# A change to a kernel

A Trainium2 kernel in Tile. Each change is traced through the code before it is run; then its result is given, and at the end why.

## The inputs

From the reference program:

~~~python
D_MODEL = 1024
BATCH = 1
SEQ = 512
DEPTH = 2
GRID_W = 64
CTX_LEN = 256
BRANCH_W = 512
NA_HEADS = 8
NA_DH = BRANCH_W // NA_HEADS
NA_WIN_R = 8
NA_WIN_C = 16
DA_HEADS = 4
DA_DH = 64
DA_VD = 2 * DA_DH
DA_QK = DA_HEADS * 2 * DA_DH
GM_GROUPS = 4
GM_CHUNK = 128
GM_GW = BRANCH_W // GM_GROUPS
N_BRANCH = 3
N_EXPERTS = 16
EC_CAPACITY = 2
EXPERT_FF = 1024
Q_BLOCK = 128
ROPE_THETA = 10000.0
ROPE_AXIS = DA_DH // 2
N_MOD = 6
EPS = 1e-6
KV_SIZES = (BRANCH_W, BRANCH_W, DA_QK, DA_HEADS * DA_VD)
Q_SIZES = (BRANCH_W, DA_QK, BRANCH_W, BRANCH_W, N_BRANCH * D_MODEL)
KV_COLS = sum(KV_SIZES)
PROJ_COLS = KV_COLS + sum(Q_SIZES)
kernel_name = "hybrid_na_diff_gmlp_ec_block"
_drawn_inputs = setup_inputs
def setup_inputs(seed: int = 0) -> dict:
    key = jax.random.key(seed)
    ks = jax.random.split(key, 32)
    f32 = jnp.float32
    def nrm(k, shape, scale):
        return jax.random.normal(k, shape, f32) * scale
    D = D_MODEL
    return {
        "x": nrm(ks[0], (BATCH, SEQ, D), 1.0),
        "c": nrm(ks[1], (BATCH, D), 1.0),
        "ctx": nrm(ks[2], (BATCH, CTX_LEN, D), 1.0),
        "c_ctx": nrm(ks[3], (D,), 1.0),
        "w_ada": nrm(ks[4], (DEPTH, D, N_MOD * D), 0.5 * D ** -0.5),
        "b_ada": nrm(ks[5], (DEPTH, N_MOD * D), 0.02),
        "g_norm1": 1.0 + nrm(ks[6], (DEPTH, D), 0.05),
        "g_norm2": 1.0 + nrm(ks[7], (DEPTH, D), 0.05),
        "w_in": nrm(ks[8], (DEPTH, D, PROJ_COLS), D ** -0.5),
        "na_rpb": nrm(ks[9], (DEPTH, NA_HEADS, 2 * NA_WIN_R - 1, 2 * NA_WIN_C - 1), 0.1),
        "da_lam_q1": nrm(ks[10], (DEPTH, DA_DH), 0.1),
        "da_lam_k1": nrm(ks[11], (DEPTH, DA_DH), 0.1),
        "da_lam_q2": nrm(ks[12], (DEPTH, DA_DH), 0.1),
        "da_lam_k2": nrm(ks[13], (DEPTH, DA_DH), 0.1),
        "da_subln_g": 1.0 + nrm(ks[14], (DEPTH, DA_VD), 0.05),
        "gm_ln_g": 1.0 + nrm(ks[15], (DEPTH, BRANCH_W), 0.05),
        "gm_ln_b": nrm(ks[16], (DEPTH, BRANCH_W), 0.02),
        "gm_w_s": nrm(ks[17], (DEPTH, GM_GROUPS, GM_CHUNK, GM_CHUNK), GM_CHUNK ** -0.5),
        "gm_b_s": 1.0 + nrm(ks[18], (DEPTH, GM_GROUPS, GM_CHUNK), 0.1),
        "w_branch": nrm(ks[19], (DEPTH, N_BRANCH, BRANCH_W, D), BRANCH_W ** -0.5),
        "w_out": nrm(ks[20], (DEPTH, D, D), D ** -0.5),
        "w_router": nrm(ks[21], (DEPTH, D, N_EXPERTS), D ** -0.5),
        "w_e1": nrm(ks[22], (DEPTH, N_EXPERTS, D, EXPERT_FF), D ** -0.5),
        "w_e3": nrm(ks[23], (DEPTH, N_EXPERTS, D, EXPERT_FF), D ** -0.5),
        "w_e2": nrm(ks[24], (DEPTH, N_EXPERTS, EXPERT_FF, D), EXPERT_FF ** -0.5),
        "g_final": 1.0 + nrm(ks[25], (D,), 0.05),
    }
def setup_inputs(seed=0):
    import zlib
    import numpy as np
    out = dict(_drawn_inputs(seed))
    spreads = {}
    factors = {'g_norm1': 2.838,
     'g_norm2': 3.796,
     'na_rpb': 8.0,
     'da_lam_q1': 6.356,
     'da_lam_k1': 8.0,
     'da_lam_q2': 25.567,
     'da_lam_k2': 3.178,
     'da_subln_g': 5.892,
     'gm_ln_g': 5.93,
     'gm_ln_b': 8.0,
     'gm_b_s': 3.165}
    for name, (base, spread) in spreads.items():
        noise = np.random.default_rng([zlib.crc32(name.encode()), seed]).standard_normal(out[name].shape)
        drawn = base * np.exp(spread * noise) if base else spread * noise
        out[name] = jnp.asarray(drawn.astype(out[name].dtype))
    for name, factor in factors.items():
        out[name] = (out[name] * factor).astype(out[name].dtype)
    return out
~~~

## The kernel

This version passes the check below. Parts that the changes do not touch are left out, as marked.

~~~python
import math
from contextlib import ExitStack
import numpy as np
import concourse.bass as bass
import concourse.tile as tile
from concourse import mybir
from concourse.masks import make_identity
F32 = mybir.dt.float32
F32R = mybir.dt.float32r
BF16 = mybir.dt.bfloat16
I32 = mybir.dt.int32
U32 = mybir.dt.uint32
AF = mybir.ActivationFunctionType
ALU = mybir.AluOpType
AX = mybir.AxisListType
PSUM = bass.MemoryType.PSUM
DRAM = bass.MemoryType.DRAM
P = 128
D = 1024
KD = D // P
NLAT = 512
NCTX = 256
DEPTH = 2
NEXP = 16
FF = 1024
CAPL = 2 * NLAT // NEXP
CAPC = 2 * NCTX // NEXP
BW = 512
EPS = 1e-6
NEG = -1e30
GRID = 64
KSTART = (0, 128, 256, None)
def fr(ap):
    return ap.bitcast(F32)
class Ctx:
    def __init__(self, **kw):
        self.__dict__.update(kw)
class Filler:
    def __init__(self, side, dense, sparse):
        self.q, self.side, self.ended, self.us = [], list(side), set(), 0.0
        self.dense, self.sparse = 1.0 / dense, 1.0 / sparse
        self.rate = self.dense
        self.left, self.pumps, self.carry = 0.0, 1, 0.0
    def push(self, name, gen, us=0.0):
        self.q.append((name, gen))
        self.left += us
    def plan(self, us, pumps):
        self.left, self.pumps, self.carry = us, pumps, 0.0
    def step(self):
# ... lines 50 to 52 left out
        except StopIteration:
            self.q.pop(0)
            self.ended.add(name)
            return 0.0
        self.us += us * self.rate
        self.left -= us
        while self.side and self.us >= 1.0:
            self.us -= 1.0
            self.side.pop(0)()
        return us
    def finish(self, name):
        while name not in self.ended:
            self.step()
    def run(self, us):
        while us > 0 and self.q:
            us -= self.step()
    def pump(self):
        self.carry += max(self.left, 0.0) / max(self.pumps, 1)
        self.pumps -= 1
        self.rate = self.sparse
        while self.carry > 0 and self.q:
            self.carry -= self.step()
        self.rate = self.dense
    def done(self):
        assert not self.q
        while self.side:
            self.side.pop(0)()
def interleave(a, b):
    gens = [a, b]
    while gens:
        for g in list(gens):
            try:
                yield next(g)
            except StopIteration:
                gens.remove(g)
class Trunk:
    def __init__(self, tc, es, t):
        self.tc, self.nc, self.t = tc, tc.nc, t
        self.sb = es.enter_context(tc.tile_pool(name="sb", bufs=1))
        self.ps = es.enter_context(tc.tile_pool(name="ps", bufs=1, space=PSUM))
        self.dr = es.enter_context(tc.tile_pool(name="dr", bufs=1, space=DRAM))
        self.uid = 0
        self.early = {}
    BUFS = {"h": 12, "m": 4, "y": 4, "v": 4, "k3": 4, "q": 2, "tg": 3, "w2": 4, "e": 4, "raw": 5, "w": 6, "st": 24, "tk": 8}
    def tl(self, shape, dt, tag):
        self.uid += 1
        return self.sb.tile(shape, dt, tag=tag, bufs=self.BUFS[tag], name=f"{tag}_{self.uid}")
    def const(self, shape, dt, name):
        return self.sb.tile(shape, dt, tag=name, bufs=1, name=name)
    def p1(self, shape):
        self.uid += 1
        return self.ps.tile(shape, F32, tag="p1", bufs=4, name=f"p1_{self.uid}")
    def p2(self, shape):
        self.uid += 1
        return self.ps.tile(shape, F32, tag="p2", bufs=2, name=f"p2_{self.uid}")
    def st(self, w=1):
        return self.tl([P, w], F32, "st")
    def dram(self, shape, name):
        return self.dr.tile(shape, F32, tag=name, bufs=1, name=name)
    def load_w(self, key, tag="raw"):
        raw = self.tl([P, 1024], F32, tag)
        src = self.t[key[0]]
        for i in key[1:]:
            src = src[i]
        self.nc.sync.dma_start(raw, src)
        return raw
    def split_w(self, raw):
        nc = self.nc
        hi = self.tl([P, 1024], F32R, "w")
        nc.scalar.copy(hi, fr(raw))
        lo = self.tl([P, 1024], F32R, "w")
        nc.vector.tensor_sub(lo, fr(raw), fr(hi))
        return hi, lo
    def wchunk(self, *key):
        raw = self.early.pop(key, None)
        return self.split_w(self.load_w(key) if raw is None else raw)
    def rstd(self, ss, n):
        nc = self.nc
        v = self.st()
        nc.vector.tensor_scalar(v, ss, 1.0 / n, EPS, op0=ALU.mult, op1=ALU.add)
        r = self.st()
        nc.gpsimd.tensor_tensor(out=r, in0=v, in1=self.mhalf, op=ALU.pow)
        return r
    def row_bcast(self, cols, tag="tg"):
        nc = self.nc
        ps = self.p2([P, D])
        for k in range(KD):
            nc.tensor.transpose(ps[:, k * P:(k + 1) * P], cols[:, k:k + 1].to_broadcast([P, P]), self.ident)
        out = self.tl([P, D], F32, tag)
        nc.scalar.copy(out, ps)
        return out
    def setup(self):
        nc, t = self.nc, self.t
        self.ident = self.const([P, P], F32, "ident")
        make_identity(nc, self.ident)
        self.mhalf = self.const([P, 1], F32, "mhalf")
        nc.vector.memset(self.mhalf, -0.5)
        craw = self.st(2 * KD)
        nc.sync.dma_start(craw, t["ccT"])
        self.cs = self.const([P, KD, 2], F32, "cs")
        nc.scalar.activation(self.cs.rearrange("p k v -> p (k v)"), craw, AF.Silu)
        self.cb = [self.row_bcast(self.cs[:, :, v], "raw") for v in range(2)]
        self.bada = self.const([P, DEPTH, 48], F32, "bada")
        nc.scalar.dma_start(self.bada, t["b_ada"])
        self.gn = self.const([P, 2, DEPTH, KD], F32, "gn")
        nc.scalar.dma_start(self.gn, t["g_norm"])
        self.mod = {}
        for key, w in ((("lat", 0), 48), (("ctx", 0), 48), (("lat", 1), 48), (("ctx", 1), 16)):
            self.mod[key] = self.const([P, w], F32, f"mod{key[0]}{key[1]}")
        self.x1d = [self.dram([NLAT + NCTX, D], "x1a"), self.dram([NLAT, D], "x1b")]
        self.h2d = [self.dram([NLAT + NCTX, D], "h2a"), self.dram([NLAT, D], "h2b")]
        self.kd = {br: self.dram([4, P, 2, NCTX], f"kd{br}") for br in "ab"}
        self.vd = {br: self.dram([2, P, BW], f"vd{br}") for br in "ab"}
        self.gate = self.const([96, NEXP], F32, "gate")
        self.idx = self.const([96, NEXP], I32, "idx")
    def lam_setup(self):
        nc, t = self.nc, self.t
        self.subg = self.const([P, DEPTH], F32, "subg")
        nc.scalar.dma_start(self.subg, t["subln_g"])
        lamv = self.tl([P, DEPTH, 4, 64], F32, "w2")
        nc.scalar.dma_start(lamv, t["lamv"].partition_broadcast(P))
        self.neglam = self.const([P, DEPTH], F32, "neglam")
        for l in range(DEPTH):
            lam_init = 0.8 - 0.6 * math.exp(-0.3 * l)
            dots = self.st(2)
            dump = self.tl([P, 64], F32, "w2")
            for i in range(2):
                nc.vector.scalar_tensor_tensor(
                    out=dump, in0=lamv[:, l, 2 * i, :], scalar=1.0, in1=lamv[:, l, 2 * i + 1, :],
                    op0=ALU.mult, op1=ALU.mult, accum_out=dots[:, i:i + 1])
            ex = self.st(2)
            nc.scalar.activation(ex, dots, AF.Exp)
# ... lines 185 to 188 left out
    def ada_first(self):
        nc, t = self.nc, self.t
        acc = self.p2([2, D])
        xps = []
        for k in range(KD):
            self.ada_tile(0, k, "v")
            raw = self.load_w(("w_ada0", k), "m")
            for q in range(2):
                nc.tensor.matmul(acc[:, q * 512:(q + 1) * 512], lhsT=self.cs[:, k, :],
                                 rhs=fr(raw)[:, q * 512:(q + 1) * 512], start=(k == 0), stop=(k == KD - 1))
            if k == 1:
                xn = self.load_norm(t["ctx"], 0, 2, "y")
            if k == 5:
                xps = [self.xpose(xn, NCTX, d, 2) for d in range(0, KD, 2)]
        rows = self.tl([2, D], F32, "e")
        nc.scalar.copy(rows[:, :512], acc[:, :512])
        nc.vector.tensor_copy(rows[:, 512:], acc[:, 512:])
        tp = self.p2([P, 8, 2])
        for j in range(8):
            nc.tensor.transpose(tp[:, j, :], rows[:, j * P:(j + 1) * P], self.ident[:2, :2])
        for v, s in enumerate(("lat", "ctx")):
            nc.vector.tensor_copy(self.mod[s, 0][:, 8:16], tp[:, :, v])
        self.ada_bias(0, 0, 16)
        return xps
    def ada_tile(self, l, j, tag="raw"):
        nc = self.nc
        raw = self.load_w(("w_adaT", l, j), tag)
        vs = [(0, "lat")] + ([(1, "ctx")] if l == 0 or j < 16 else [])
        dump = self.tl([P, 1024], BF16, "w2")
        for v, s in vs:
            nc.vector.scalar_tensor_tensor(out=dump, in0=fr(raw), scalar=1.0, in1=self.cb[v],
                                           op0=ALU.mult, op1=ALU.mult, accum_out=self.mod[s, l][:, j:j + 1])
    def ada_bias(self, l, j0, j1):
        nc = self.nc
        for s in ("lat", "ctx"):
            e = min(j1, 16) if (s == "ctx" and l == 1) else j1
            if e > j0:
                m = self.mod[s, l][:, j0:e]
                nc.vector.tensor_add(m, m, self.bada[:, l, j0:e])
    def ab(self, s, l, which):
        nc = self.nc
        m = self.mod[s, l]
        o = 24 * which
        a = self.const([P, KD], F32, f"modA{s}{l}{which}")
        nc.vector.scalar_tensor_tensor(out=a, in0=m[:, o + 8:o + 16], scalar=1.0, in1=self.gn[:, which, l, :],
                                       op0=ALU.add, op1=ALU.mult)
        return a, m[:, o:o + 8]
    def norm_tile(self, x):
        nc = self.nc
        dump = self.tl([P, D], BF16, "w2")
        ss = self.st()
        nc.scalar.activation(dump, x, AF.Square, accum_out=ss)
        nc.vector.tensor_scalar_mul(x, x, self.rstd(ss, D))
    def pages(self, n):
        if n == NLAT:
            return [self.tl([P, 2, n], F32R, "h") for _ in range(KD)]
        pp = [self.tl([P, 2, 2, n], F32R, "h") for _ in range(KD // 2)]
        return [v[:, i] for v in pp for i in range(2)]
    def xpose(self, xn, n, d0, nd):
        ps = self.p1([P, nd, n])
        for j in range(nd):
            for i in range(n // P):
                self.nc.tensor.transpose(ps[:, j, i * P:(i + 1) * P], xn[i][:, (d0 + j) * P:(d0 + j + 1) * P], self.ident)
        return ps
    def mod_split(self, ps, a, b, d, hd, n):
        nc = self.nc
        tmp = self.tl([P, n], F32, "w2")
        nc.scalar.activation(tmp, ps, AF.Identity, scale=a[:, d:d + 1], bias=b[:, d:d + 1])
        (nc.scalar.copy if d % 2 else nc.vector.tensor_copy)(hd[:, 0, :], tmp)
        nc.vector.tensor_sub(hd[:, 1, :], tmp, fr(hd[:, 0, :]))
    def g_hT(self, xn, n, ab, h, xps=None):
        a, b = ab
        h.extend(self.pages(n))
        nd = NLAT // n
        for d0 in range(0, KD, nd):
            ps = xps[d0 // nd] if xps else self.xpose(xn, n, d0, nd)
            for j in range(nd):
                self.mod_split(ps[:, j, :], a, b, d0 + j, h[d0 + j], n)
            yield 0.5
    PAIRS = ((0, 0), (0, 1), (1, 0))
    def g_proj(self, w, h, n, ps):
        nc = self.nc
        for k in range(KD):
            for i, (a, b) in enumerate(self.PAIRS):
                nc.tensor.matmul(ps, lhsT=w[a][:, k * P:(k + 1) * P], rhs=h[k][:, b, :],
                                 start=(k == 0 and i == 0), stop=(k == KD - 1 and i == 2))
            yield 3 * n / 2400
    def natural(self, key, h, n, half):
        nc = self.nc
        banks = [self.p1([P, BW]) for _ in range(n // P)]
        for q in range(4):
            w = self.wchunk(*key, half * 4 + q)
            for kk in range(2):
                k = 2 * q + kk
                for i, ps in enumerate(banks):
                    for p, (a, b) in enumerate(self.PAIRS):
                        nc.tensor.matmul(ps, lhsT=h[k][:, a, i * P:(i + 1) * P],
                                         rhs=w[b][:, kk * BW:(kk + 1) * BW],
                                         start=(k == 0 and p == 0), stop=(k == KD - 1 and p == 2))
        return banks
    def split_ps(self, hi, lo, ps, scale=1.0):
        nc = self.nc
        nc.scalar.activation(hi, ps, AF.Copy, scale=scale)
        nc.vector.scalar_tensor_tensor(out=lo, in0=ps, scalar=scale, in1=fr(hi), op0=ALU.mult, op1=ALU.subtract)
    def split_k(self, K, cols, src):
        nc = self.nc
        for h in range(2):
            own, other = slice(64 * h, 64 * h + 64), slice(64 - 64 * h, 128 - 64 * h)
            nc.scalar.copy(K[h][own, cols], src[own])
            nc.vector.tensor_tensor(out=K[h][other, cols], in0=src[own], in1=fr(K[h][own, cols]), op=ALU.subtract)
    def split_q(self, Q, segs, src, scale):
        nc = self.nc
        for h in range(2):
            own, other = slice(64 * h, 64 * h + 64), slice(64 - 64 * h, 128 - 64 * h)
            for d, s0, w in segs:
                x, hi = src[own, s0:s0 + w], Q[own, h, d:d + w]
                nc.scalar.activation(hi, x, AF.Copy, scale=scale)
                nc.vector.scalar_tensor_tensor(out=Q[own, 2, d:d + w], in0=x, scalar=scale, in1=fr(hi),
                                               op0=ALU.mult, op1=ALU.subtract)
            nc.scalar.dma_start(fr(Q[other, h, :]), fr(Q[own, h, :]))
    def g_values(self, c, br, c0):
        nc, t = self.nc, self.t
        l, n, hc = c.l, c.n, c.hc
        V = [self.tl([P, 2, BW], F32, "v") for _ in range(3 if c.lat else 1)]
        V = [v[:, i, :] for v in V for i in range(2)]
        c.V[br] = V
        if c.lat and hc is None:
            for i in range(2):
                nc.sync.dma_start(V[4 + i], self.vd[br][i])
        def place(vt, m, base, g):
            tp = self.p1([P, m // P, P])
            for i in range(m // P):
                nc.tensor.transpose(tp[:, i, :], vt[:, i * P:(i + 1) * P], self.ident)
            for i in range(m // P):
                nc.scalar.copy(V[base + i][:, g * P:(g + 1) * P], tp[:, i, :])
        prev = None
        for g in range(4):
            w = self.wchunk("w_in", l, c0 + g)
            for hh, m, base in ((c.h, n, 0),) + (((hc, NCTX, 4),) if hc is not None else ()):
                ps = self.p1([P, m])
                yield from self.g_proj(w, hh, m, ps)
# ... lines 330 to 340 left out
    def g_keys(self, c, br, idx, w, K):
        nc = self.nc
        if not c.lat:
            for a in range(2):
                nc.sync.dma_start(self.kd[br][idx, :, a], fr(K[a][:, :NCTX]))
        elif c.hc is None:
            for a in range(2):
                nc.sync.dma_start(fr(K[a][:, NLAT:]), self.kd[br][idx, :, a])
        else:
            ps = self.p1([P, NCTX])
            yield from self.g_proj(w, c.hc, NCTX, ps)
            self.split_k(K, slice(NLAT, 768), ps)
    def g_qk(self, c, br, idx):
# ... lines 354 to 358 left out
        K = [self.tl([P, 768 if c.lat else NCTX], F32R, "k3") for _ in range(2)]
# ... lines 360 to 367 left out
        Q = self.tl([P, 3, n], F32R, "q")
# ... lines 369 to 376 left out
    def g_gates(self, c, br, j):
        nc, t = self.nc, self.t
        if j % 2 == 0:
            c.tg[br, j // 2] = self.tl([P, 2, c.n], F32, "tg")
        wg = self.wchunk("w_in", c.l, (12, 32, 48)[br] + j)
        gps = self.p1([P, c.n])
        yield from self.g_proj(wg, c.h, c.n, gps)
        nc.scalar.activation(c.tg[br, j // 2][:, j % 2, :], gps, AF.Tanh, scale=0.5)
# ... lines 385 to 417 left out
    def ytiles(self, n):
        if n == NLAT:
            return [self.tl([P, 2, n], F32R, "y") for _ in range(4)]
        yy = [self.tl([P, 2, 2, n], F32R, "y") for _ in range(2)]
        return [v[:, i] for v in yy for i in range(2)]
    def scores(self, ps, Q, h, qs, k):
        nc = self.nc
        rows = slice(64 * h, 64 * h + 64)
        nc.tensor.matmul(ps, lhsT=Q[:, h, qs], rhs=k, start=True, stop=False)
        nc.tensor.matmul(ps, lhsT=Q[rows, 2, qs], rhs=k[rows], start=False, stop=True)
# ... lines 428 to 432 left out
        prev = None
# ... lines 434 to 449 left out
    def neighbourhood(self, c, F):
        nc, t = self.nc, self.t
        l, n, lat = c.l, c.n, c.lat
# ... lines 453 to 455 left out
        W = nt * P
        st = {}
        ypsd = {}
        def pre(u):
            pr, b = u
            if b == 0:
                F.finish(("kqa", pr))
        def S(u):
            pr, b = u
            K, Q = c.KQ["a", pr]
# ... lines 466 to 514 left out
        def T(u):
            pr_t, pT = st[u]
            for hh in range(2):
                tps = self.p1([P, W])
                for j in range(nt):
                    nc.tensor.transpose(tps[:, j * P:(j + 1) * P], pr_t[hh][:, j * P:(j + 1) * P], self.ident)
                nc.scalar.copy(pT[hh], tps)
        def PV(u):
# ... lines 523 to 525 left out
            V = c.V["a"]
# ... lines 527 to 535 left out
        def post(u):
            pr, b = u
            if b < nb - 1:
                return
            yps = ypsd[pr]
            if lat:
                self.split_ps(y[pr][:, 0, 64:], y[pr][:, 1, 64:], yps[:, :448])
                self.split_ps(y[pr][:, 0, :64], y[pr][:, 1, :64], yps[:, 448:])
            else:
                self.split_ps(y[pr][:, 0, :], y[pr][:, 1, :], yps)
        self.pipeline(F, [(pr, b) for pr in range(4) for b in range(nb)], pre, S, soft, T, PV, post)
        return y
    def rope(self, c, ps, scale):
        nc = self.nc
        t1 = self.tl([P, NLAT], F32, "w2")
        nc.vector.scalar_tensor_tensor(out=t1, in0=ps, scalar=scale, in1=c.rope[:, 0, :], op0=ALU.mult, op1=ALU.mult)
        t2 = self.tl([P, NLAT], F32, "w2")
        for g in range(4):
            src = slice(32 * g, 32 * g + 32)
            d = g ^ 1
            nc.vector.scalar_tensor_tensor(out=t2[32 * d:32 * d + 32, :], in0=ps[src, :], scalar=scale,
                                           in1=c.rope[src, 1, :], op0=ALU.mult, op1=ALU.mult)
        nc.vector.tensor_add(t1, t1, t2)
        return t1
    def differential(self, c, F, y):
        nc, t = self.nc, self.t
        l, n, lat = c.l, c.n, c.lat
# ... lines 563 to 565 left out
        st = {}
        def pre(u):
            hd, b = u
            if b == 0:
                F.finish(("kqb", hd))
        def S(u):
            hd, b = u
            K, Q = c.KQ["b", hd]
            qs = slice(b * P, (b + 1) * P)
            pss = []
            for m in range(2):
                ps = self.p2([P, nk])
                if lat:
                    self.scores(ps[:, n:], Q, m, qs, K[m][:, n:])
                self.scores(ps[:, :n], Q, m, qs, K[m][:, :n])
                pss.append(ps)
            st[u] = pss
        def soft(u):
            pss = st[u]
            ex, sm, rc = [], [], []
            for m in range(2):
                nm = self.st()
                nc.vector.tensor_reduce(out=nm, in_=pss[m], axis=AX.X, op=ALU.max, negate=True)
                e = self.tl([P, nk], F32, "e")
                s1 = self.st()
# ... lines 591 to 597 left out
            nc.vector.scalar_tensor_tensor(out=rat, in0=sm[0], scalar=self.neglam[:, l:l + 1], in1=rc[1],
                                           op0=ALU.mult, op1=ALU.mult)
            nc.vector.scalar_tensor_tensor(out=ex[0], in0=ex[1], scalar=rat, in1=ex[0], op0=ALU.mult, op1=ALU.add)
            st[u] = [ex[0], rc[0]]
        def T(u):
            ex, rc = st[u]
            pT = self.tl([P, nk], F32, "e")
            for g in range(0, nt, 3):
                w = min(3, nt - g)
                tps = self.p1([P, w * P])
                for j in range(w):
                    nc.tensor.transpose(tps[:, j * P:(j + 1) * P], ex[:, (g + j) * P:(g + j + 1) * P], self.ident)
                nc.scalar.copy(pT[:, g * P:(g + w) * P], tps)
            st[u] = [pT, rc]
        def PV(u):
# ... lines 613 to 615 left out
            V = c.V["b"]
            ops = self.p1([P, P])
            for j in range(nt):
                nc.tensor.matmul(ops, lhsT=pT[:, j * P:(j + 1) * P], rhs=V[j][:, hd * P:(hd + 1) * P],
                                 start=(j == 0), stop=(j == nt - 1))
            on = self.tl([P, P], F32, "w2")
            ss = self.st()
            nc.scalar.activation(on, ops, AF.Square, scale=rc, accum_out=ss)
            r = self.rstd(ss, P)
            sc = self.st()
# ... lines 626 to 628 left out
        def post(u):
            hd, b = u
            qs = slice(b * P, (b + 1) * P)
            F.finish("mergeA")
            if not y:
                y.extend(self.ytiles(n))
            ot = self.p1([P, P])
            nc.tensor.transpose(ot, st[u], self.ident)
            g = self.subg[:, l:l + 1]
            nc.scalar.activation(y[hd][:, 0, qs], ot, AF.Copy, scale=g)
            nc.vector.scalar_tensor_tensor(out=y[hd][:, 1, qs], in0=ot, scalar=g, in1=fr(y[hd][:, 0, qs]),
                                           op0=ALU.mult, op1=ALU.subtract)
        self.pipeline(F, [(hd, b) for hd in range(4) for b in range(nb)], pre, S, soft, T, PV, post)
        return y
    def g_gmlp_v(self, c):
        nc, t = self.nc, self.t
        l, n, lat = c.l, c.n, c.lat
# ... lines 646 to 650 left out
        def place(vt, g):
            tp = self.p1([P, nch, P])
            for i in range(nch):
                sl = slice(i, n, 4) if lat else slice(i * P, (i + 1) * P)
                nc.tensor.transpose(tp[:, i, :], vt[:, sl], self.ident)
            for i in range(nch):
                nc.scalar.copy(vn[i][:, g * P:(g + 1) * P], tp[:, i, :])
        def norm(x):
            bs = self.st(6)
            nc.vector.bn_stats(bs, x)
            mv = self.st(2)
            nc.vector.bn_aggr(mv, bs)
            r = self.rstd(mv[:, 1:2], 1)
            nc.vector.tensor_scalar(x, x, mv[:, 0:1], r, op0=ALU.subtract, op1=ALU.mult)
            nc.vector.tensor_mul(x, x, lnr[:, 0, :])
            nc.vector.tensor_add(x, x, lnr[:, 1, :])
        prev = None
        for g in range(4):
            w = self.wchunk("w_in", l, 40 + g)
            ps = self.p1([P, n])
            yield from self.g_proj(w, c.h, n, ps)
            vt = self.tl([P, n], F32, "w2")
            nc.scalar.activation(vt, ps, AF.Gelu_apprx_tanh)
            if prev is not None:
                place(*prev)
                yield 0.1 * nch
            prev = (vt, g)
        place(*prev)
        yield 0.1 * nch
        c.vn = vn
        c.norms = [lambda x=x: norm(x) for x in vn]
    def g_gmlp_u(self, c, y):
        nc, t = self.nc, self.t
        l, n, lat = c.l, c.n, c.lat
        nch = n // P
        key = "lat" if lat else "ctx"
        while c.norms:
            c.norms.pop(0)()
        wb = self.tl([P, 2, 4, P], F32, "e")
        ws, bs = wb[:, 0], wb[:, 1]
        nc.sync.dma_start(ws, t["gm_w_" + key][l])
        nc.sync.dma_start(bs, t["gm_b_" + key][l].partition_broadcast(P))
        for g in range(4):
# ... lines 694 to 708 left out
            else:
                nc.vector.tensor_mul(u, u, mb)
            nc.scalar.copy(y[g][:, 0, :], u)
            nc.vector.tensor_sub(y[g][:, 1, :], u, fr(y[g][:, 0, :]))
    def g_rope(self, c):
        if c.lat:
            c.rope = self.tl([P, 2, NLAT], F32, "v")
            self.nc.sync.dma_start(c.rope, self.t["rope"])
        yield from self.g_qk(c, "b", 0)
    def mix(self, c, F, first, last=None):
        u = 24 * c.n / 2400
        uk = u + (24 * NCTX / 2400 if c.hc is not None else 0)
        c.F = F
        F.push(("kqa", 0), first)
# ... lines 723 to 735 left out
        for i in range(1, 4):
            kq = self.g_qk(c, "b", i)
            F.push(("kqb", i), interleave(kq, c.mid) if i == 3 and c.mid is not None else kq)
            for j in (0, 1) if i == 1 else (2, 3) if i == 2 else (4, 5):
                F.push(("gb", j), self.g_gates(c, 1, j))
# ... lines 741 to 743 left out
        F.finish("gv")
        F.side[:0] = [lambda: c.norms and c.norms.pop(0)()] * 4
        F.push("mergeB", self.g_merge(c, 1, yB))
        F.finish("mergeB")
# ... lines 748 to 750 left out
        mc = self.g_merge(c, 2, yC)
        F.push("mergeC", mc if last is None else interleave(mc, last))
        F.finish("mergeC")
        F.done()
    def out_ctx(self, c):
        nc, t = self.nc, self.t
        xt = [self.tl([P, D], F32, "y") for _ in range(2)]
        for i in range(2):
            nc.sync.dma_start(xt[i], t["ctx"][i * P:(i + 1) * P, :])
        gt = self.row_bcast(self.mod["ctx", 0][:, 16:24])
        for half in range(2):
            hs = slice(half * BW, (half + 1) * BW)
            for i, ps in enumerate(self.natural(("w_outc", 0), c.mh, NCTX, half)):
                tmp = self.tl([P, BW], F32, "w2")
                nc.vector.tensor_mul(tmp, ps, gt[:, hs])
                nc.vector.tensor_add(xt[i][:, hs], xt[i][:, hs], tmp)
        for i in range(2):
            nc.sync.dma_start(self.x1d[0][NLAT + i * P:NLAT + (i + 1) * P, :], xt[i])
    def load_router(self, l):
        wr = self.tl([P, KD, NEXP], F32, "tk")
        self.nc.sync.dma_start(wr, self.t["w_router"][l])
        return wr
    def route_setup(self, s, l, rtag):
        nc = self.nc
        n = NLAT if s == "lat" else NCTX
        a, b = self.ab(s, l, 1)
        wr = self.load_router(l)
        wra = self.tl([P, KD, NEXP], F32, "tk")
        nc.vector.tensor_tensor(out=wra, in0=wr, in1=a[:, :, None].to_broadcast([P, KD, NEXP]), op=ALU.mult)
        ps = self.p1([P, NEXP])
        for d in range(KD):
            nc.tensor.matmul(ps, lhsT=b[:, d:d + 1].to_broadcast([P, P]), rhs=wr[:, d, :], start=(d == 0), stop=(d == KD - 1))
        b0 = self.tl([P, NEXP], F32, "tk")
        nc.vector.tensor_copy(b0, ps)
        work = self.tl([48, 256] if s == "lat" else [NEXP, n], F32, "k3" if s == "lat" else "w2")
        if s == "lat":
            nc.vector.memset(work, 0.0)
        return Ctx(n=n, l=l, wra=wra, b0=b0, a2=self.row_bcast(a, rtag), b2=self.row_bcast(b, rtag),
                   work=work, base=0 if s == "lat" else NLAT, xT={}, r={}, aff={})
    def route_T(self, R, i, x):
        nc = self.nc
        dump = self.tl([P, D], BF16, "w2")
        ss = self.st()
        nc.scalar.activation(dump, x, AF.Square, accum_out=ss)
        R.r[i] = self.rstd(ss, D)
        R.xT[i] = []
        for g in range(2):
            ps = self.p1([P, 4, P])
            for j in range(4):
                d = 4 * g + j
                nc.tensor.transpose(ps[:, j, :], x[:, d * P:(d + 1) * P], self.ident)
            o = self.tl([P, 4, P], F32, "w2")
            (nc.vector.tensor_copy if g else nc.scalar.copy)(o, ps)
            R.xT[i].append(o)
    def route_L(self, R, i):
        nc = self.nc
        xT = R.xT.pop(i)
        lg = self.p1([P, NEXP])
        for d in range(KD):
            nc.tensor.matmul(lg, lhsT=xT[d // 4][:, d % 4, :], rhs=R.wra[:, d, :], start=(d == 0), stop=(d == KD - 1))
        t = self.tl([P, NEXP], F32, "tk")
        nc.vector.scalar_tensor_tensor(out=t, in0=lg, scalar=R.r[i], in1=R.b0, op0=ALU.mult, op1=ALU.add)
        nm = self.st()
        nc.vector.tensor_reduce(out=nm, in_=t, axis=AX.X, op=ALU.max, negate=True)
        sm = self.st()
        nc.scalar.activation(t, t, AF.Exp, bias=nm, accum_out=sm)
        nc.vector.reciprocal(sm, sm)
        nc.vector.tensor_scalar_mul(t, t, sm)
        R.aff[i] = t
    def route_M(self, R, i):
        nc = self.nc
        t = R.aff.pop(i)
        ap_ = self.p1([NEXP, P])
        nc.tensor.transpose(ap_, t, self.ident)
        if R.n == NCTX:
            nc.vector.tensor_copy(R.work[:, i * P:(i + 1) * P], ap_)
            return
        src = ap_.rearrange("p (c j m) -> p m j c", j=2, m=4)
        for h in range(2):
            rows = slice(32 * h, 32 * h + NEXP)
            dst = R.work[rows, :].rearrange("p (m j c) -> p m j c", j=2, c=GRID)
            cp = (nc.vector.tensor_copy, nc.scalar.copy)[h]
            for j in range(2):
                x = src[:, 2 * h:2 * h + 2, j, :]
                if i:
                    cp(dst[:, :, j, 16 * i - 8:16 * i + 8], x)
                else:
                    cp(dst[:, :, j, 56:64], x[:, :, 0:8])
                    cp(dst[:, :, j, 0:8], x[:, :, 8:16])
    def route_h2(self, R, i, x, out):
        nc = self.nc
        nc.vector.scalar_tensor_tensor(out=out, in0=x, scalar=R.r[i], in1=R.a2, op0=ALU.mult, op1=ALU.mult)
        (nc.gpsimd if R.n == NLAT else nc.vector).tensor_tensor(out=out, in0=out, in1=R.b2, op=ALU.add)
        r0 = R.base + i * P
        nc.sync.dma_start(self.h2d[R.l][r0:r0 + P, :], out)
    def g_topk(self, work, n):
        nc = self.nc
        lat = n == NLAT
        cap, np_ = (CAPL, 48) if lat else (CAPC, NEXP)
        v = self.tl([np_, cap], F32, "tk")
        ix = self.tl([np_, cap], U32, "tk")
        for r in range(cap // 8):
            s = slice(8 * r, 8 * r + 8)
            nc.vector.max(v[:, s], work)
            nc.vector.max_index(ix[:, s], v[:, s], work)
            nc.vector.match_replace(work, v[:, s], work, -1.0)
            yield 0.0
        ixf = self.tl([np_, cap], F32, "tk")
        if not lat:
            nc.vector.tensor_scalar(ixf, ix, float(NLAT), None, op0=ALU.add)
            tp = self.p1([P, 2, NEXP])
            for i, src in enumerate((ixf, v)):
                nc.tensor.transpose(tp[:cap, i, :], src, self.ident[:NEXP, :NEXP])
            nc.vector.tensor_copy(self.idx[64:96, :], tp[:cap, 0, :])
            nc.vector.tensor_copy(self.gate[64:96, :], tp[:cap, 1, :])
            yield 0.2
            return
        A, B = slice(0, NEXP), slice(32, 32 + NEXP)
        vr = self.tl([np_, cap], F32, "tk")
        nc.scalar.copy(vr[B, :], v[B, ::-1])
        tpa, tpb = self.p1([P, 2, NEXP]), self.p1([P, 2, NEXP])
        nc.tensor.transpose(tpa[:cap, 0, :], v[A, :], self.ident[A, A])
        nc.tensor.transpose(tpb[:cap, 0, :], vr[B, :], self.ident[B, B])
        a = self.tl([np_, cap], U32, "tk")
        nc.vector.tensor_scalar(a, ix, 8, None, op0=ALU.add)
        nc.vector.tensor_scalar(a, a, 63, 3, op0=ALU.bitwise_and, op1=ALU.logical_shift_left)
        b = self.tl([np_, cap], U32, "tk")
        nc.vector.tensor_scalar(b, ix, 4, 4, op0=ALU.logical_shift_right, op1=ALU.bitwise_and)
        nc.vector.tensor_scalar(ix, ix, 7, None, op0=ALU.logical_shift_right)
        nc.vector.tensor_tensor(out=a, in0=a, in1=b, op=ALU.bitwise_or)
        nc.vector.tensor_tensor(out=ixf[A, :], in0=a[A, :], in1=ix[A, :], op=ALU.add)
        nc.vector.scalar_tensor_tensor(out=ixf[B, :], in0=a[B, ::-1], scalar=2.0, in1=ix[B, ::-1], op0=ALU.add, op1=ALU.add)
        nc.tensor.transpose(tpa[:cap, 1, :], ixf[A, :], self.ident[A, A])
        nc.tensor.transpose(tpb[:cap, 1, :], ixf[B, :], self.ident[B, B])
        c = self.tl([cap, 4, NEXP], F32, "tk")
        nc.scalar.copy(c[:, 0, :], tpa[:cap, 0, :])
        nc.scalar.copy(c[:, 1, :], tpb[:cap, 0, :])
        nc.vector.tensor_tensor(out=c[:, 2, :], in0=c[:, 0, :], in1=c[:, 1, :], op=ALU.is_ge)
        nc.vector.tensor_tensor(out=self.gate[:cap, :], in0=c[:, 0, :], in1=c[:, 1, :], op=ALU.max)
        nc.scalar.copy(c[:, 3, :], tpb[:cap, 1, :])
        d = self.tl([cap, NEXP], F32, "tk")
        nc.vector.tensor_sub(d, tpa[:cap, 1, :], c[:, 3, :])
        nc.vector.tensor_mul(d, d, c[:, 2, :])
        nc.vector.tensor_add(self.idx[:cap, :], d, c[:, 3, :])
        yield 0.2
    def g_route_ctx(self, c):
        nc = self.nc
        xs = [self.tl([P, D], F32, "h") for _ in range(2)]
        for i in range(2):
            nc.sync.dma_start(xs[i], self.x1d[0][NLAT + i * P:NLAT + (i + 1) * P, :])
        R = self.route_setup("ctx", 0, "h")
# ... lines 902 to 910 left out
        for i in range(2):
            self.route_M(R, i)
            yield 0.1
        tk = self.g_topk(R.work, NCTX)
        c.F.side[:0] = [lambda: next(tk, None)] * 6
    def tail_lat(self, c, src):
        nc, t = self.nc, self.t
# ... lines 918 to 922 left out
        R = self.route_setup("lat", l, "q")
# ... lines 924 to 931 left out
        def mm(k, i, hf, w):
            for p, (a, b) in enumerate(self.PAIRS):
                nc.tensor.matmul(banks[i][hf], lhsT=c.mh[k][:, a, i * P:(i + 1) * P],
                                 rhs=w[b][:, hf * BW:(hf + 1) * BW],
                                 start=(k == 0 and p == 0), stop=(k == KD - 1 and p == 2))
        def residual(i, hf):
            hs = slice(hf * BW, (hf + 1) * BW)
            tmp = self.tl([P, BW], F32, "w2")
            nc.vector.tensor_mul(tmp, banks[i][hf], gt[:, hs])
            nc.vector.tensor_add(xt[i][:, hs], xt[i][:, hs], tmp)
# ... lines 942 to 949 left out
        def h2(i):
            self.route_h2(R, i, xt[i], self.tl([P, D], F32, "m"))
# ... lines 952 to 968 left out
        self.route_M(R, 3)
        tk = self.g_topk(R.work, n)
        next(tk)
        h2(2)
        h2(3)
        for _ in tk:
            pass
        self.moe_load(11)
    def gt2(self, l):
        nc = self.nc
        self.gtr = self.row_bcast(self.mod["lat", l][:, 40:48])
        if l == 0:
            ps = self.p2([P, D])
            for k in range(KD):
                nc.tensor.transpose(ps[:, k * P:(k + 1) * P], self.mod["ctx", l][:, 40 + k:41 + k].to_broadcast([P, P]),
                                    self.ident)
            nc.scalar.copy(self.gtr[64:96, :], ps[64:96, :])
    MTAGS = ["e"] * 4 + ["raw"] * 5 + ["h"] * 12 + ["m"] * 4 + ["y"] * 4
    MFIRST = ["v", "tg"] + MTAGS + ["tg", "q"]
    def moe_start(self, l):
        src = []
        for e in range(-1, NEXP):
            if e + 1 < NEXP:
                src += [("w_e1", l, e + 1, k) for k in range(KD)]
            if e >= 0:
                src += [("w_e2", l, e, k) for k in range(KD)]
            if e + 1 < NEXP:
                src += [("w_e3", l, e + 1, k) for k in range(KD)]
        self.msrc, self.mraw, self.mi = src, [], 0
        self.moe_load(24)
    def moe_load(self, cnt):
        for _ in range(cnt):
            if self.mi < len(self.msrc):
                i = self.mi - len(self.MFIRST)
                tag = self.MTAGS[i % len(self.MTAGS)] if i >= 0 else self.MFIRST[self.mi]
                self.mraw.append(self.load_w(self.msrc[self.mi], tag))
                self.mi += 1
    def moe_w(self, key):
        if not self.mraw:
            self.moe_load(1)
        assert self.msrc[self.mi - len(self.mraw)] == key
        w = self.split_w(self.mraw.pop(0))
        if len(self.mraw) < 28:
            self.moe_load(1)
        return w
    def experts(self, l):
        nc = self.nc
        M = 96 if l == 0 else 64
        src, dst = self.h2d[l], self.x1d[l]
        def mm_set(ps, xt, name, e, mid=None):
            for k in range(KD):
                if k == 4 and mid is not None:
                    mid()
                w = self.moe_w((name, l, e, k))
                for i, (a, b) in enumerate(self.PAIRS):
                    for hf in range(2):
                        nc.tensor.matmul(ps[:, hf * 512:(hf + 1) * 512], lhsT=xt[a][:, k, :M],
                                         rhs=w[b][:, hf * 512:(hf + 1) * 512],
                                         start=(k == 0 and i == 0), stop=(k == KD - 1 and i == 2))
        state, got = {}, {}
        def gather(e):
            if e < NEXP:
                got[e] = self.tl([M, D], F32, "v")
                nc.gpsimd.indirect_dma_start(out=got[e], out_offset=None, in_=src[:, :],
                                             in_offset=bass.IndirectOffsetOnAxis(ap=self.idx[:M, e:e + 1], axis=0))
        def rows_T(x, tag):
            if tag == "q":
                pair = self.tl([P, 2, KD, 96], F32R, tag)
                o = [pair[:, 0], pair[:, 1]]
            else:
                o = [self.tl([P, KD, 96], F32R, tag) for _ in range(2)]
            for g in range(2):
# ... lines 1041 to 1044 left out
                s = slice(4 * g, 4 * g + 4)
                nc.scalar.copy(o[0][:, s, :M], tp)
                nc.vector.tensor_sub(o[1][:, s, :M], tp, fr(o[0][:, s, :M]))
            return o
        def stage_x(e):
            if e < NEXP:
                state["x", e] = rows_T(got.pop(e), "k3")
        def stage_h(e):
            if e >= 0:
                state["h", e] = rows_T(state.pop(("s", e)), "q")
        def stage_1(e):
            ps = self.p2([M, FF])
            mm_set(ps, state["x", e], "w_e1", e, lambda: stage_h(e - 1))
            s1 = state["s", e] = self.tl([M, FF], F32, "v")
            nc.scalar.activation(s1, ps, AF.Silu)
        def stage_3(e):
            ps = self.p2([M, FF])
            mm_set(ps, state.pop(("x", e)), "w_e3", e, lambda: stage_x(e + 1))
            s1 = state["s", e]
            nc.vector.tensor_mul(s1, s1, ps)
        def stage_2(e):
            ps = self.p2([M, D])
            mm_set(ps, state.pop(("h", e)), "w_e2", e)
            y = self.tl([M, D], F32, "tg")
            nc.vector.scalar_tensor_tensor(out=y, in0=ps, scalar=self.gate[:M, e:e + 1], in1=self.gtr[:M, :],
                                           op0=ALU.mult, op1=ALU.mult)
            nc.gpsimd.indirect_dma_start(out=dst[:, :], out_offset=bass.IndirectOffsetOnAxis(ap=self.idx[:M, e:e + 1], axis=0),
                                         in_=y, in_offset=None, compute_op=ALU.add)
        gather(0)
        gather(1)
        stage_x(0)
        stage_1(0)
        stage_3(0)
        for e in range(NEXP):
            if e + 1 < NEXP:
                stage_1(e + 1)
            else:
                stage_h(e)
            gather(e + 2)
            stage_2(e)
            if e + 1 < NEXP:
                stage_3(e + 1)
    def load_norm(self, src, r0, nt, tag):
        xs = [self.tl([P, D], F32, tag) for _ in range(nt)]
        for i, x in enumerate(xs):
            self.nc.sync.dma_start(x, src[r0 + i * P:r0 + (i + 1) * P, :])
        for x in xs:
            self.norm_tile(x)
        return xs
    def run(self):
        with self.tc.manual_schedule(engines={mybir.EngineType.PE}):
            self.run_()
    def run_(self):
        nc, t = self.nc, self.t
        self.setup()
        xps = self.ada_first()
        new = lambda l, s, n, hc=None, mid=None: Ctx(l=l, lat=s == "lat", n=n, nch=n // P, hc=hc, V={}, KQ={}, tg={}, h=[], mid=mid)
        c0 = new(0, "ctx", NCTX)
        for _ in self.g_hT(None, NCTX, self.ab("ctx", 0, 0), c0.h, xps):
            pass
        self.lam_setup()
        F = Filler([lambda j=j: self.ada_tile(0, j) for j in range(16, 24)], 8.0, 16.0)
        c1 = new(0, "lat", NLAT)
        def g_lat():
            xs = self.load_norm(t["x"], 0, 2, "m") + self.load_norm(t["x"][2 * P:], 0, 2, "v")
            yield 0.0
            yield from self.g_hT(xs, NLAT, self.ab("lat", 0, 0), c1.h)
        self.mix(c0, F, self.g_qk(c0, "a", 0), g_lat())
        self.ada_bias(0, 16, 24)
        self.out_ctx(c0)
        side = [lambda j=j: self.ada_tile(0, j) for j in range(24, 48)]
        side.append(lambda: self.ada_bias(0, 24, 48))
        side += [lambda j=j: self.ada_tile(1, j) for j in range(24)]
        side.append(lambda: self.ada_bias(1, 0, 24))
        F = Filler(side, 4.0, 13.0)
        c1.mid = self.g_route_ctx(c1)
        self.mix(c1, F, self.g_qk(c1, "a", 0))
        self.tail_lat(c1, t["x"])
        self.experts(0)
        for i in (4, 5, 0, 1):
            self.early["w_in", 1, i] = self.load_w(("w_in", 1, i))
        c2 = new(1, "lat", NLAT, [])
        xs = self.load_norm(self.x1d[0], 0, 4, "y")
        xc = self.load_norm(self.x1d[0], NLAT, 2, "m")
        for _ in self.g_hT(xs, NLAT, self.ab("lat", 1, 0), c2.h):
            pass
        first = interleave(self.g_hT(xc, NCTX, self.ab("ctx", 1, 0), c2.hc), self.g_qk(c2, "a", 0))
        self.cb = [self.row_bcast(self.cs[:, :, 0], "raw")]
        side = [lambda j=j: self.ada_tile(1, j) for j in range(24, 48)]
        side.append(lambda: self.ada_bias(1, 24, 48))
        self.mix(c2, Filler(side, 6.0, 16.0), first)
        self.tail_lat(c2, self.x1d[0])
        self.experts(1)
        gf = self.tl([P, D], F32, "tg")
        nc.sync.dma_start(gf, t["g_final"].partition_broadcast(P))
        for i in range(4):
            x = self.tl([P, D], F32, "y")
            nc.sync.dma_start(x, self.x1d[1][i * P:(i + 1) * P, :])
            dump = self.tl([P, D], BF16, "w2")
            ss = self.st()
            nc.scalar.activation(dump, x, AF.Square, accum_out=ss)
            nc.vector.scalar_tensor_tensor(out=x, in0=x, scalar=self.rstd(ss, D), in1=gf, op0=ALU.mult, op1=ALU.mult)
            nc.scalar.dma_start(t["out"][i * P:(i + 1) * P, :], x)
def lat_order():
    i = np.arange(NLAT)
    c = (i // 8 - 8) % GRID
    s = i % 8
    r = 2 * (s % 4) + s // 4
    return r, c
def blocks(w):
    k, n = w.shape
    return w.reshape(k // P, P, n // P, P).transpose(2, 1, 0, 3).reshape(n // P, P, k)
def rows2(w):
    k, n = w.shape
    return w.reshape(k // (2 * P), 2, P, n).transpose(0, 2, 1, 3).reshape(k // (2 * P), P, 2 * n)
def layout(inp):
    f = np.float32
    r, c = lat_order()
    perm = r * GRID + c
    a = {}
    a["x"] = inp["x"][0][perm]
# ... lines 1166 to 1181 left out
        ka, va, kb, vb, qa, qb, u, v, g = [w[:, o[i]:o[i + 1]] for i in range(9)]
        kb, qb = kb[:, qkp], qb[:, qkp]
# ... lines 1184 to 1198 left out
    i = np.arange(P)
    pos = (i % 2) * GRID + (i // 2 - 8) % GRID
    ws, bs = inp["gm_w_s"], inp["gm_b_s"]
    a["gm_w_lat"] = ws[:, :, pos][:, :, :, pos].transpose(0, 3, 1, 2)
# ... lines 1203 to 1209 left out
    for b in range(4):
        qi = (64 + 128 * b + np.arange(128)) % NLAT
        ki = np.concatenate([tiles[j] for j in kt[b]])
        qr, qc, kr, kc = r[qi][:, None], c[qi][:, None], r[ki][None], c[ki][None]
        cs = np.clip(qc - 8, 0, GRID - 16)
        ok = (kc >= cs) & (kc < cs + 16)
        rel = (kr - qr + 7) * ncol + (kc - qc + 15)
# ... lines 1217 to 1232 left out
def kernel(**inputs):
# ... lines 1234 to 1239 left out
    for name, v in lay.items():
        v = np.ascontiguousarray(v)
        arrays[f"in_{name}"] = v
        aps[name] = nc.dram_tensor(f"in_{name}", v.shape, mybir.dt.from_np(v.dtype), kind="ExternalInput").ap()
    aps["out"] = nc.dram_tensor("out_0", (NLAT, D), F32, kind="ExternalOutput").ap()
    with tile.TileContext(nc) as tc:
        with ExitStack() as es:
            Trunk(tc, es, aps).run()
    res = run_bass_kernel_spmd(nc, [arrays], core_ids=[0])
# ... lines 1249 to 1253 left out
~~~

## The check

Each version is built for the chip and then run in the instruction-level simulator with its race detector on. The run must end, and the outputs must be finite and agree with the reference within bounds. A version can fail by a data race, a semaphore race, a deadlock, NaN or inf, wrong values, a read of memory that it has not written, or a refusal by the build. The simulator fills memory that was never written with NaN and refuses most reads of bytes that still belong to an earlier tile. Tile gives a tile its slot at its first write; tiles of one tag take their slots in the order in which the code first writes them, while other ready work may be reordered; a deadlock over slots is found when the kernel is built.

## Change 1, to the kernel above

~~~diff
--- before.py
+++ after.py
@@ -93,7 +93,7 @@
         self.dr = es.enter_context(tc.tile_pool(name="dr", bufs=1, space=DRAM))
         self.uid = 0
         self.early = {}
-    BUFS = {"h": 12, "m": 4, "y": 4, "v": 4, "k3": 4, "q": 2, "tg": 3, "w2": 4, "e": 4, "raw": 5, "w": 6, "st": 24, "tk": 8}
+    BUFS = {"h": 12, "m": 4, "y": 4, "v": 4, "k3": 4, "q": 2, "tg": 3, "w2": 4, "e": 6, "raw": 5, "w": 6, "st": 24, "tk": 8}
     def tl(self, shape, dt, tag):
         self.uid += 1
         return self.sb.tile(shape, dt, tag=tag, bufs=self.BUFS[tag], name=f"{tag}_{self.uid}")
@@ -1092,9 +1092,6 @@
             self.norm_tile(x)
         return xs
     def run(self):
-        with self.tc.manual_schedule(engines={mybir.EngineType.PE}):
-            self.run_()
-    def run_(self):
         nc, t = self.nc, self.t
         self.setup()
         xps = self.ada_first()
~~~

### Trace

1. The diff has two hunks.
 - Hunk 1: `BUFS["e"]` goes from 4 to 6. It touches SBUF pool `sb`, tag `e`, and no shape.
 - Hunk 2: `run` loses `with self.tc.manual_schedule(engines={mybir.EngineType.PE})`, and the old body of `run_` becomes `run`. It touches the order of TensorE instructions, and through it the first writes of PSUM tags `p1` (4 slots) and `p2` (2 slots).

2. Names after hunk 2. `kernel` calls `Trunk(tc, es, aps).run()`. No printed line calls `run_`, and the joined body begins with `nc, t = self.nc, self.t`. The call resolves.

3. Tile size of tag `e`. `rows = self.tl([2, D], F32, "e")` takes 1024 × 4 = 4096 bytes per partition, although it has two rows, because a slot is reserved on all partitions. `wb = self.tl([P, 2, 4, P], F32, "e")` is also 4096, and `e = self.tl([P, nk], F32, "e")` with nk = 768 would be 3072. `MTAGS` loads [P,1024] F32 tiles there, 4096 again. The slot is therefore at least 4096, and the tag grows from 16384 to 24576 bytes.

4. Does the growth fit? Sum of the other tags, bytes per partition:
 - `h`: 12 × 4096 = 49152 ([P,2,512]).
 - `m`, `y`, `v`: 4 × 4096 = 16384 each, 49152 together.
 - `k3`: 4 × 3072 = 12288 (768 columns, or KD × 96).
 - `q`: 2 × 6144 = 12288 ([P,3,512], or [P,2,8,96]).
 - `tg`: 3 × 4096 = 12288.
 - `w2`: 4 × 2048 = 8192.
 - `raw`: 5 × 4096 = 20480.
 - `w`: 6 × 4096 = 24576.
 - `st`: 24 × 64 = 1536, set by `self.st(2 * KD)`.
 - `tk`: 8 × 512 = 4096, set by [P,8,16].
 These come to 194048.

5. Constants: `ident` 512, `cs` 64, `bada` 384, `gn` 128, the four `mod` tiles 192 × 3 + 64 = 640, `gate` and `idx` 64 each, seven `modA` tiles 7 × 32 = 224. `mhalf`, `subg` and `neglam` are taken as 32 each, 96 in all. The sum is 2176. Unseen lines could only add to this.

6. Totals. Before: 194048 + 2176 + 16384 = 212608. After: 194048 + 2176 + 24576 = 220800. The Trainium skill's SBUF page gives 224 KiB active per partition less 16 KiB of descriptor scratch, about 208 KiB, or 212992 bytes. The old total lies 384 bytes below that, which agrees with the passing version. The new one is 7808 bytes above it. Rounding of small tiles cannot recover that amount.

7. Could tags share space over time? Every tag comes from the one pool `sb`, entered in the `ExitStack` that closes after `run`. A tag holds its full `bufs` slots of its largest tile while the pool lives, so the two extra slots have nowhere to go.

8. PSUM: `p1` takes 4 × 2 KiB, since every tile is at most 512 fp32, and `p2` takes 2 × 4 KiB. That is 16 KiB, all eight banks, and neither hunk changes it.

9. Can the lost PE order break data? Accumulation groups such as `start=(k == 0 and i == 0)` in `g_proj` write one PSUM tile each, and live tiles have separate banks. The dependency tracking orders writes to the same tile. In `scores`, the latent call writes columns `n:` and then `:n` of a `p2` tile. With n = 512, these lie in banks 1 and 0, so one `start` cannot clear the other's bits. No race shows in printed lines.

10. Can the lost PE order block slots? `xps` holds all four `p1` slots across the rest of `ada_first`, until `g_hT` reads them. Meanwhile `acc` and `tp` use `p2`. The first writes of a tag keep code order, so a later `p1` tile cannot overtake `xps`. In `pipeline` and `mix` several generators share `p1`, `w` and `w2`; priority order on PE could there cross a slot wait. Those bodies are partly left out, so a cycle is neither shown nor excluded.

11. Weighing. The space overrun is arithmetic on printed shapes and occurs on every schedule. The slot deadlock is only possible, and would need a build that had first found room for the pool. The forecast is a refusal by the build for lack of SBUF space, with a scheduling deadlock as the lesser alternative.

Verdict before the run: the build refuses it (chance of passing: 6 in 100).

### Result

The version was refused by the build.

~~~text
ValueError: Not enough space for pool "sb" with 215.625 kb per partition, max_allocated=0 in MemoryType.SB. There was 207.8740234375 kb per partition left
  Pool allocated at kernel.py:91
  line 1243, in kernel: with ExitStack() as es:
~~~

## Trying a fix

Steps 4 to 6 found it: pool "sb" at 215.625 kb is their 220800 bytes, against 207.874 kb. `"e": 6` set it off. A repair must shed 7938 bytes; printed lines prove no other tag spare, since `early` and `cb` need five `raw`, so `e` returns to 4.

~~~diff
--- before.py
+++ after.py
@@ -94,5 +94,5 @@
         self.uid = 0
         self.early = {}
-    BUFS = {"h": 12, "m": 4, "y": 4, "v": 4, "k3": 4, "q": 2, "tg": 3, "w2": 4, "e": 6, "raw": 5, "w": 6, "st": 24, "tk": 8}
+    BUFS = {"h": 12, "m": 4, "y": 4, "v": 4, "k3": 4, "q": 2, "tg": 3, "w2": 4, "e": 4, "raw": 5, "w": 6, "st": 24, "tk": 8}
     def tl(self, shape, dt, tag):
         self.uid += 1
~~~

The pool returns to 212608 bytes, 207.625 kb, below the 207.874 kb of the message, so the refusal over space goes. The freed TensorE order of the change stays. Its risk is what the first fault hid: matmuls that run ahead may close a cycle over `p1`, `p2` or `w` slots. The left-out lines of `pipeline` and `tail_lat` keep that open. Chance of passing: 60 in 100.

The patched version passed the check.

The run confirms that four `e` slots fit and that the build and the check accept the version without `manual_schedule`; it was not run on a chip. The patch cures the fault for the check, gives up the two added `e` slots and keeps the freed TensorE order. "A repair must shed 7938 bytes" is false: 7937 suffice. The reason given concerns `raw` alone; whether another tag could spare two slots was not tested.

## Why change 1 failed

The message reports the broken rule: the whole pool must fit in the room left per partition. In Tile every tag whose tiles are placed without `offset=` keeps its own `bufs` slots, each as large as that tag's largest tile padded to 32 bytes, and the total reckoned that way is exactly the size in the message. Before the change these lines were protected by a margin of 255 bytes, so even one more `e` slot would not have fitted. The removal of `manual_schedule` plays no part in the refusal.

On a chip. The build refuses this version, so no program exists and nothing reaches a chip.

The trace in hindsight. The forecast was right. Steps 3 to 6 decided it.

Step 6 is false in its limit, "or 212992 bytes". The room left was 212863 bytes, so "384 bytes below" should be 255 and "7808 bytes above it" should be 7937. The Trainium skill's approximate 208 KiB was taken as exact.

Step 5 guessed 32 bytes each for `mhalf`, `subg` and `neglam`; the exact total supports that. Step 10 rested on left-out lines and left a slot cycle open. The patched version has no `manual_schedule` and passed, so with four `e` slots the freed TensorE order brought neither a deadlock nor wrong values in the check. No second fault showed.

To carry over. When `bufs` of a tag rises in a pool that is nearly full, multiply the added slots by the tag's largest tile and sum the whole pool in bytes, constants included. Treat the skill's 208 KiB as approximate, since the builder here left 129 bytes less.
